# A change to a kernel

A Trainium2 kernel in raw Bass. Each change is traced through the code before it is run; then its result is given, and at the end why.

## The inputs

From the reference program:

~~~python
D_MODEL = 1024
BATCH = 1
SEQ = 1024
DEPTH = 1
DEC_BATCH = 8
DEC_SEQ = 1
PAST_LEN = 8192
PAGE_SIZE = 128
HGRN_HEADS = 8
HGRN_DK = 128
HGRN_F = HGRN_HEADS * HGRN_DK
HGRN_DV = D_MODEL // HGRN_HEADS
HGRN_V = HGRN_HEADS * HGRN_DV
HGRN_CHUNK = 64
LRU_WIDTH = D_MODEL
LRU_BLOCKS = 8
LRU_BW = LRU_WIDTH // LRU_BLOCKS
LRU_C = 8.0
CONV_W = 4
D_FF = 2816
EPS = 1e-6
IN_SPLITS = (HGRN_F, HGRN_F, HGRN_V, HGRN_V, LRU_WIDTH, LRU_WIDTH, D_MODEL, D_MODEL)
IN_WIDTH = HGRN_F * 2 + HGRN_V * 2 + LRU_WIDTH * 2 + D_MODEL * 2
kernel_name = "hgrn2_rglru_gated_macaron_step"
_drawn_inputs = setup_inputs
def setup_inputs(seed: int = 0) -> dict:
    key = jax.random.key(seed)
    ks = jax.random.split(key, 32)
    f32 = jnp.float32
    nrm = lambda k, shape, s: (jax.random.normal(k, shape, f32) * s)
    gain = lambda k, shape: 1.0 + 0.05 * jax.random.normal(k, shape, f32)
    u = jax.random.uniform(ks[20], (DEPTH, LRU_WIDTH), f32, 0.9, 0.999)
    sl = u ** (1.0 / LRU_C)
    lam = jnp.log(sl) - jnp.log1p(-sl)
    return {
        "x_prompt": nrm(ks[0], (BATCH, SEQ, D_MODEL), 1.0),
        "x_sample": nrm(ks[1], (DEC_BATCH, DEC_SEQ, D_MODEL), 1.0),
        "state_hgrn": nrm(ks[2], (DEPTH, DEC_BATCH, HGRN_HEADS, HGRN_DK, HGRN_DV), 0.5),
        "state_lru": nrm(ks[3], (DEPTH, DEC_BATCH, LRU_WIDTH), 0.5),
        "state_conv": nrm(ks[4], (DEPTH, DEC_BATCH, CONV_W - 1, LRU_WIDTH), 1.0),
        "ffn1_norm": gain(ks[5], (DEPTH, D_MODEL)),
        "ffn1_w_gate": nrm(ks[6], (DEPTH, D_MODEL, D_FF), D_MODEL ** -0.5),
        "ffn1_w_up": nrm(ks[7], (DEPTH, D_MODEL, D_FF), D_MODEL ** -0.5),
        "ffn1_w_down": nrm(ks[8], (DEPTH, D_FF, D_MODEL), D_FF ** -0.5),
        "mix_norm": gain(ks[9], (DEPTH, D_MODEL)),
        "w_in": nrm(ks[10], (DEPTH, D_MODEL, IN_WIDTH), D_MODEL ** -0.5),
        "hgrn_lower_bounds": nrm(ks[11], (DEPTH + 1, HGRN_F), 0.1),
        "hgrn_out_norm": gain(ks[12], (DEPTH, HGRN_V)),
        "conv_w": nrm(ks[13], (DEPTH, CONV_W, LRU_WIDTH), CONV_W ** -0.5),
        "conv_b": nrm(ks[14], (DEPTH, LRU_WIDTH), 0.01),
        "lru_w_a": nrm(ks[15], (DEPTH, LRU_BLOCKS, LRU_BW, LRU_BW), LRU_BW ** -0.5),
        "lru_b_a": nrm(ks[16], (DEPTH, LRU_WIDTH), 0.01),
        "lru_w_x": nrm(ks[17], (DEPTH, LRU_BLOCKS, LRU_BW, LRU_BW), LRU_BW ** -0.5),
        "lru_b_x": nrm(ks[18], (DEPTH, LRU_WIDTH), 0.01),
        "lru_lambda": lam,
        "w_a_up": nrm(ks[21], (DEPTH, HGRN_V, D_MODEL), HGRN_V ** -0.5),
        "w_b_up": nrm(ks[22], (DEPTH, LRU_WIDTH, D_MODEL), LRU_WIDTH ** -0.5),
        "w_out": nrm(ks[23], (DEPTH, D_MODEL, D_MODEL), D_MODEL ** -0.5),
        "ffn2_norm": gain(ks[24], (DEPTH, D_MODEL)),
        "ffn2_w_gate": nrm(ks[25], (DEPTH, D_MODEL, D_FF), D_MODEL ** -0.5),
        "ffn2_w_up": nrm(ks[26], (DEPTH, D_MODEL, D_FF), D_MODEL ** -0.5),
        "ffn2_w_down": nrm(ks[27], (DEPTH, D_FF, D_MODEL), D_FF ** -0.5),
        "final_norm": gain(ks[28], (D_MODEL,)),
    }
def setup_inputs(seed=0):
    import zlib
    import numpy as np
    out = dict(_drawn_inputs(seed))
    spreads = {}
    factors = {'hgrn_out_norm': 3.738, 'lru_b_a': 22.194, 'lru_b_x': 8.0, 'ffn2_norm': 3.013}
    for name, (base, spread) in spreads.items():
        noise = np.random.default_rng([zlib.crc32(name.encode()), seed]).standard_normal(out[name].shape)
        drawn = base * np.exp(spread * noise) if base else spread * noise
        out[name] = __import__('jax').numpy.asarray(drawn.astype(out[name].dtype))
    for name, factor in factors.items():
        out[name] = (out[name] * factor).astype(out[name].dtype)
    return out
~~~

## The kernel

This version passes the check below. Parts that the changes do not touch are left out, as marked.

~~~python
from contextlib import ExitStack
import concourse.bass as bass
from concourse import mybir
ALU = mybir.AluOpType
ACT = mybir.ActivationFunctionType
F32 = mybir.dt.float32
F32R = mybir.dt.float32r
BF16 = mybir.dt.bfloat16
U8 = mybir.dt.uint8
P = 128
D = 1024
KT = D // P
SEQ = 1024
DEC = 8
T = SEQ + DEC
NT = 3
TG = T // NT
FT = 2816 // P
PAIRS = FT // 2
HEADS = 8
CHUNK = 64
TILES = SEQ // P
EPS = 1e-6
(G1, GMIX, G2, GFIN, GO, CB, CW0, CW1, CW2, CW3, BA, BX, LAM, LB0, LB1) = range(15)
NVEC = 15
FFN_SLABS = 3 * FT
SLAB_FFN1 = 0
SLAB_A = SLAB_FFN1 + FFN_SLABS
SLAB_MA = SLAB_A + 4 * HEADS
SLAB_B = SLAB_MA + 2 * KT
SLAB_MB = SLAB_B + 2 * KT
SLAB_OUT = SLAB_MB + 2 * KT
SLAB_FFN2 = SLAB_OUT + KT
SLABS = SLAB_FFN2 + FFN_SLABS
class Names(dict):
    def __getattr__(self, name):
        return self[name]
    def __setattr__(self, name, value):
        self[name] = value
def tg(t):
    return slice(t * TG, (t + 1) * TG)
def wait(eng, sem, value):
    if not (isinstance(value, int) and value <= 0):
        eng.wait_ge(sem, value)
def wait_apart(eng, sem, value, passed):
    eng.wait_ge(sem, value)
    eng.sem_inc(passed)
class Slab:
    def __init__(self, first, per, i, c):
        self.number = i * per + (first + c)
        self.pair = i * (per // 2) + (first + c) // 2
        self.buf = (first + c) % 2
def load_slab(sp, k, slab):
    wait(sp, k.slab_ready, slab.number - 1)
    src = k.w_slabs[bass.ds(slab.number, 1)].rearrange("a p c -> p (a c)")
    sp.dma_start(k.raw[slab.buf][:, :], src).then_inc(k.slab_loaded[slab.buf], 16)
def split_hi(act, k, slab, slot):
    act.wait_ge(k.slab_loaded[slab.buf], slab.pair * 16 + 16)
    act.activation(k.w_hi[slot][:, :], k.raw[slab.buf][:, :], ACT.Copy).then_inc(k.slab_hi, 1)
def split_lo(dve, k, slab, slot):
    dve.wait_ge(k.slab_hi, slab.number + 1)
    dve.tensor_tensor(k.w_lo[slot][:, :], k.raw[slab.buf][:, :], k.w_hi[slot][:, :].bitcast(F32),
                      ALU.subtract).then_inc(k.slab_ready, 1)
def weight(k, slot, b):
    cols = slice(b * P, (b + 1) * P)
    return k.w_hi[slot][:, cols], k.w_lo[slot][:, cols]
def three(pe, out, w, x, start, stop):
    (wh, wl), (xh, xl) = w, x
    pe.matmul(out, wh, xh, start=start, stop=False)
    pe.matmul(out, wh, xl, start=False, stop=False)
    return pe.matmul(out, wl, xh, start=False, stop=stop)
def product(pe, k, out, slot, hi, lo, cols, tiles=range(KT)):
    for m in tiles:
        last = three(pe, out, weight(k, slot, m), (hi[:, m, cols], lo[:, m, cols]), m == 0, m == KT - 1)
    return last
def norm_square(act, k, s, t, m):
    n = KT * t + m
    s.x_ready(act, t, m)
    if n >= 4:
        act.wait_ge(s.added, 7 * ((n - 4) // KT) + max((n - 4) % KT, 1))
    act.activation(k.square[n % 4][:, :], k.x[:, m, tg(t)], ACT.Square).then_inc(s.squared, 1)
def norm_rstd(act, k, s, t):
    act.wait_ge(s.mean_ready, t + 1)
    act.activation(k.rstd[:, tg(t)], k.bank[s.bank][:, 0:TG], ACT.Ln, bias=k.eps[:, 0:1]).then_inc(s.ln, 1)
    act.wait_ge(s.ln, t + 1)
    act.activation(k.rstd[:, tg(t)], k.rstd[:, tg(t)], ACT.Exp, scale=-0.5).then_inc(s.rstd_ready, 1)
def norm_hi(act, k, s, t, m):
    if not s.final:
        act.wait_ge(s.h_ready, t * KT + m + 1)
        act.activation(k.h_hi[:, m, tg(t)], k.htmp[m % 4][:, :], ACT.Copy).then_inc(s.h_hi, 1)
def norm_behind_scalar(act, k, s, early=False):
    for m in range(KT):
        norm_square(act, k, s, 0, m)
    for m in range(KT):
        norm_square(act, k, s, 1, m)
        if m == 3:
            norm_rstd(act, k, s, 0)
    norm_hi(act, k, s, 0, 0)
    for m in range(KT):
        if m + 1 < KT:
            norm_hi(act, k, s, 0, m + 1)
        if early and m == KT - 2:
            norm_rstd(act, k, s, 1)
        norm_square(act, k, s, 2, m)
    if s.spill:
        act.dma_start(k.x_dram, k.x[:, :, :].rearrange("p m t -> p (m t)")).then_inc(k.x_spilled, 16)
    if not early:
        norm_rstd(act, k, s, 1)
    for m in range(KT):
        norm_hi(act, k, s, 1, m)
def norm_last_scalar(act, k, s, between=lambda: None):
    norm_rstd(act, k, s, 2)
    between()
    for m in range(KT):
        norm_hi(act, k, s, 2, m)
def norm_first_scalar(act, k, s):
    for m in range(KT):
        norm_square(act, k, s, 0, m)
    split_hi(act, k, Slab(0, 2, 0, 0), 0)
    for m in range(4):
        norm_square(act, k, s, 1, m)
    norm_rstd(act, k, s, 0)
    for m in range(KT):
        norm_hi(act, k, s, 0, m)
        if m < 4:
            norm_square(act, k, s, 1, 4 + m)
    split_hi(act, k, Slab(0, 2, 0, 1), 1)
    for m in range(4):
        norm_square(act, k, s, 2, m)
    norm_rstd(act, k, s, 1)
    for m in range(KT):
        norm_hi(act, k, s, 1, m)
        if m < 4:
            norm_square(act, k, s, 2, 4 + m)
    norm_last_scalar(act, k, s)
def norm_low(eng, k, s, t, m):
    eng.wait_ge(s.h_hi, t * KT + m + 1)
    eng.tensor_tensor(k.h_lo[:, m, tg(t)], k.htmp[m % 4][:, :], k.h_hi[:, m, tg(t)].bitcast(F32),
                      ALU.subtract).then_inc(s.h_lo_pool if on_pool(s, t, m) else s.h_lo, 1)
def on_pool(s, t, m):
    return t >= s.pool_from and m % 2 == 1
def lows(s, t, m, pool):
    return sum(on_pool(s, n // KT, n % KT) == pool for n in range(KT * t + m + 1))
def norm_add(eng, k, s, t, m):
    eng.wait_ge(s.squared, KT * t + m + 1)
    if m > 1:
        eng.wait_ge(s.added, 7 * t + m - 1)
    before = k.square[0] if m == 1 else k.sumsq[t % 2]
    eng.tensor_tensor(k.sumsq[t % 2][:, :], before[:, :], k.square[m % 4][:, :], ALU.add).then_inc(s.added, 1)
def norm_gpsimd(pool, k, s, first=0):
    wait(pool, s.added, 7 * first)
    for t in range(first, NT):
        wait(pool, s.mean_ready, t - 1)
        for m in range(1, KT):
            norm_add(pool, k, s, t, m)
    if not s.final:
        for n in range(KT, NT * KT):
            if on_pool(s, n // KT, n % KT):
                norm_low(pool, k, s, n // KT, n % KT)
def norm_mean(pe, k, s, t):
    pe.wait_ge(s.added, 7 * (t + 1))
    wait(pe, s.ln, t)
    pe.matmul(k.bank[s.bank][:, 0:TG], k.ones_d[:, :], k.sumsq[t % 2][:, :], start=True, stop=True)\
        .then_inc(s.mean_ready, 1)
def norm_ready(pe, s, t):
    pe.wait_ge(s.h_lo, lows(s, t, KT - 1, False))
    if t >= s.pool_from:
        pe.wait_ge(s.h_lo_pool, lows(s, t, KT - 1, True))
def norm_apply(dve, k, s, t, m):
    if m == 0:
        dve.wait_ge(s.rstd_ready, t + 1)
    if s.final:
        dve.scalar_tensor_tensor(k.y[:, m, tg(t)], k.x[:, m, tg(t)], k.vec[:, s.gain, m:m + 1],
                                 k.rstd[:, tg(t)], ALU.mult, ALU.mult).then_inc(s.h_ready, 1)
        return
    n = KT * t + m
    if n >= 4:
        dve.wait_ge(s.h_hi, n - 3)
        former = divmod(n - 4, KT)
        if on_pool(s, *former):
            dve.wait_ge(s.h_lo_pool, lows(s, *former, True))
        else:
            dve.wait_ge(s.h_lo, lows(s, *former, False))
    dve.scalar_tensor_tensor(k.htmp[m % 4][:, :], k.x[:, m, tg(t)], k.vec[:, s.gain, m:m + 1],
                             k.rstd[:, tg(t)], ALU.mult, ALU.mult).then_inc(s.h_ready, 1)
    if m and not on_pool(s, t, m - 1):
        norm_low(dve, k, s, t, m - 1)
    if m == KT - 1 and not on_pool(s, t, m):
        norm_low(dve, k, s, t, m)
def norm_first_vector(dve, k, s, between):
    for m in range(1, KT):
        norm_add(dve, k, s, 0, m)
    for t in range(NT):
        if t < 2:
            split_lo(dve, k, Slab(0, 2, 0, t), t)
        between[t]()
        for m in range(KT):
            norm_apply(dve, k, s, t, m)
def norm_behind_vector(dve, k, s, add):
    norm_apply(dve, k, s, 0, 0)
    for m in range(KT):
        if m + 1 < KT:
            norm_apply(dve, k, s, 0, m + 1)
        add(m)
    for t in (1, 2):
        for m in range(KT):
            norm_apply(dve, k, s, t, m)
def ffn_slot(s, c):
    return (c + s.shift) % 6
def ffn_tensor(pe, k, s):
    def unit(i, f, t, which):
        u = i * 6 + (3 * f + t)
        slot = ffn_slot(s, 2 * f + (which == "up"))
        if which == "gate":
            wait(pe, s.gate_used, u - 1)
            bank, ready = k.bank[(3 * f + t) % 2], s.gate_ready
        else:
            wait(pe, s.hidden, u - 1)
            bank, ready = k.bank[2 + (3 * f + t) % 2], s.up_ready
        product(pe, k, bank[:, 0:TG], slot, k.h_hi, k.h_lo, tg(t)).then_inc(ready, 1)
    def group(i, first=False, last=False):
        for f in range(2):
            if first and f == 0:
                for t in range(NT):
                    norm_ready(pe, s.norm, t)
                    for c, which in enumerate(("gate", "up")):
                        if t == 0:
# ... lines 228 to 230 left out
                        unit(i, f, t, which)
                        if t == 0 and c == s.norm.mean_behind:
                            norm_mean(pe, k, s.norm, 2)
                continue
            for c, which in enumerate(("gate", "up")):
# ... lines 236 to 255 left out
    def ahead(i, last, c):
        if not last:
            split_hi(act, k, Slab(s.first, 6, i, c + 6), ffn_slot(s, c))
        elif s.next_slabs > c:
            split_hi(act, k, Slab(s.first + FFN_SLABS, 0, 0, c), c)
    def silu(i, f, t):
        u = i * 6 + (3 * f + t)
        act.wait_ge(s.gate_ready, u + 1)
        wait(act, s.hidden, u - 2)
        act.activation(k.gate[:, tg(t)], k.bank[(3 * f + t) % 2][:, 0:TG], ACT.Silu).then_inc(s.gate_used, 1)
    def high(i, f, t):
        act.wait_ge(s.hidden, i * 6 + (3 * f + t + 1))
        act.activation(k.hid_hi[:, f, tg(t)], k.hid[(3 * f + t) % 2][:, :], ACT.Copy).then_inc(s.hidden_hi, 1)
# ... lines 269 to 304 left out
def ffn_vector(dve, k, s):
    def ahead(i, last, c):
        if not last:
            split_lo(dve, k, Slab(s.first, 6, i, c + 6), ffn_slot(s, c))
        elif s.next_slabs > c:
            split_lo(dve, k, Slab(s.first + FFN_SLABS, 0, 0, c), c)
    def hidden(i, f, t):
        u = i * 6 + (3 * f + t)
        dve.wait_ge(s.up_ready, u + 1)
        dve.wait_ge(s.gate_used, u + 1)
        wait(dve, s.hidden_hi, u - 1)
        dve.tensor_tensor(k.hid[(3 * f + t) % 2][:, :], k.gate[:, tg(t)], k.bank[2 + (3 * f + t) % 2][:, 0:TG],
                          ALU.mult).then_inc(s.hidden, 1)
    def low(i, f, t):
        dve.wait_ge(s.hidden_hi, i * 6 + (3 * f + t + 1))
        dve.tensor_tensor(k.hid_lo[:, f, tg(t)], k.hid[(3 * f + t) % 2][:, :], k.hid_hi[:, f, tg(t)].bitcast(F32),
                          ALU.subtract).then_inc(s.hidden_lo, 1)
    def group(i, first=False, last=False):
# ... lines 323 to 344 left out
        def add(t, m):
            dve.wait_ge(s.down_ready, i * 24 + (8 * t + m + 1))
            dve.scalar_tensor_tensor(k.x[:, m, tg(t)], k.bank[4 + m % 4][:, 0:TG], 0.5, k.x[:, m, tg(t)],
                                     ALU.mult, ALU.add).then_inc(s.down_used, 1)
# ... lines 349 to 353 left out
        if last:
            norm_behind_vector(dve, k, s.next_norm, lambda m: add(2, m))
            return
        ahead(i, last, 4)
# ... lines 358 to 362 left out
UNITS = 12
V_UNIT = 6
G_UNIT = 9
FIRST = [(c, t) for t in range(NT) for c in (0, 1, 3)] + [(2, t) for t in range(NT)]
def branch_a(engine, first, body):
    first()
    body(1, True, True)
    with engine.Fori(2, HEADS) as j:
        body(j, True, True)
    body(HEADS, False, True)
def mean_banks(proj):
    return (3, 4, 5) if proj else (6, 7, 0)
def a_tensor(pe, k, s):
    def keys(h, n):
        tok = slice(n * P, (n + 1) * P)
        wait(pe, s.kt_used, h * 9 + n)
        pe.transpose(k.bank[4][:, 0:P], k.ke[:, tok], k.ident[:, :]).then_inc(s.kt_ready, 1)
        wait(pe, s.sc_used, h * 8 + n)
        pe.matmul(k.bank[5][:, 0:P], k.ke[:, tok], k.qe[:, tok], start=True, stop=True).then_inc(s.sc_ready, 1)
    def updates(h, n):
        pe.wait_ge(s.kt_used, h * 9 + (n + 1))
        wait(pe, s.u_used, h * 16 + 2 * n)
        for c in range(2):
            rows = slice(c * CHUNK, (c + 1) * CHUNK)
            pe.matmul(k.bank[6 + c][:, 0:P], k.kt[n % 2][rows, :], k.v[rows, n, :], start=True, stop=True)\
                .then_inc(s.u_ready, 1)
    def output(h, n):
        pe.wait_ge(s.state, h * 17 + (2 * n + 2))
        pe.wait_ge(s.sc_used, h * 8 + (n + 1))
        wait(pe, s.o_used, h * 9 + n)
        o = k.bank[3]
        for c in range(2):
            cols = slice(n * P + c * CHUNK, n * P + (c + 1) * CHUNK)
            pe.matmul(o[:, c * CHUNK:(c + 1) * CHUNK], k.s[(2 * n + c) % 4][:, :], k.qe[:, cols],
                      start=c == 0, stop=False, skip_group_check=True)
        pe.matmul(o[:, 0:P], k.v[:, n, :], k.sc[n % 2][:, :], start=False, stop=True, skip_group_check=True)\
            .then_inc(s.o_ready, 1)
# ... lines 400 to 426 left out
            last.then_inc(s.o_ready, 1)
    def means(h, banks):
        pe.wait_ge(s.squared, h * 1 + 1)
        pe.wait_ge(s.kt_used, h * 9 + 9)
        for t in range(NT):
            pe.matmul(k.bank[banks[t]][:, 0:TG], k.ones_h[:, :], k.sq[:, tg(t)], start=True, stop=True)\
                .then_inc(s.mean_ready, 1)
    def turn():
        for n in range(TILES + 1):
            rows = min(P, T - n * P)
            last = pe.transpose(k.bank[(6, 7, 4)[n // 4]][0:rows, (n % 4) * P:(n % 4 + 1) * P],
                                k.f[:, n * P:n * P + rows], k.ident[:, :])
            if n in (3, 7, 8):
                last.then_inc(s.vt_ready, 1)
    def iteration(j, proj, core):
        h = j - 1
        def free(c):
            wait(pe, s.unit_used, j * UNITS + (c - 2))
            return k.bank[c % 3]
        for half in range(12):
            u = half // 2
            if proj:
                c, t = u // 3, u % 3
                if half % 2 == 0:
                    if t == 0:
                        pe.wait_ge(k.slab_ready, Slab(SLAB_A, 4, j, c).number + 1)
                    bank = free(u)
                last = product(pe, k, bank[:, 0:TG], c, k.h_hi, k.h_lo, tg(t),
                               range(4 * (half % 2), 4 * (half % 2) + 4))
                if half % 2:
                    last.then_inc(s.unit_ready, 1)
            if not proj:
                merge_gate_tensor(pe, k, s.merge, 0, u // 3, u % 3, half % 2)
            if core:
                slot(h, half)
        if proj:
            pe.wait_ge(k.slab_ready, Slab(SLAB_A, 4, j, 2).number + 1)
        for c in range(3):
            if proj:
                bank = free(V_UNIT + c)
                product(pe, k, bank[:, 0:TG], 2, k.h_hi, k.h_lo, tg(c), range(0, 4))
            if core and c == 0:
                if not proj:
                    pe.wait_ge(s.merge.gate_used, 4)
                means(h, mean_banks(proj))
            if proj:
                product(pe, k, bank[:, 0:TG], 2, k.h_hi, k.h_lo, tg(c), range(4, 8)).then_inc(s.unit_ready, 1)
        if proj:
            pe.wait_ge(k.slab_ready, Slab(SLAB_A, 4, j, 3).number + 1)
            for t in range(NT):
                bank = free(G_UNIT + t)
                product(pe, k, bank[:, 0:TG], 3, k.h_hi, k.h_lo, tg(t)).then_inc(s.unit_ready, 1)
                if t == 0:
                    pe.wait_ge(s.unit_used, j * UNITS + (V_UNIT + 3))
                    pe.wait_ge(s.ln, h * 3 + 3)
                    turn()
    def first():
        for u, (c, t) in enumerate(FIRST):
            if t == 0:
                pe.wait_ge(k.slab_ready, SLAB_A + c + 1)
            if c == 0:
                norm_ready(pe, s.norm, t)
            wait(pe, s.unit_used, u - 2)
            product(pe, k, k.bank[u % 3][:, 0:TG], c, k.h_hi, k.h_lo, tg(t)).then_inc(s.unit_ready, 1)
            if u == 0:
                norm_mean(pe, k, s.norm, 2)
        pe.wait_ge(s.unit_used, UNITS)
        turn()
    branch_a(pe, first, iteration)
def a_scalar(act, k, s):
    def slot(h, n):
        if 1 <= n < 9:
            m = n - 1
            for c in range(2):
                act.wait_ge(s.u_ready, h * 18 + (2 * m + c + 1))
                if m >= 2:
                    act.wait_ge(s.state, h * 17 + (2 * m - 1))
                act.activation(k.ue[m % 2][:, c, :], k.bank[6 + c][:, 0:P], ACT.Identity,
                               scale=k.el[:, 2 * m + c:2 * m + c + 1]).then_inc(s.u_used, 1)
        if n < 9:
            rows = P if n < 8 else DEC
            act.wait_ge(s.kt_ready, h * 9 + (n + 1))
            if n >= 2:
                act.wait_ge(s.u_ready, h * 18 + 2 * (n - 1))
            act.activation(k.kt[n % 2][0:rows, :], k.bank[4][0:rows, 0:P], ACT.Copy).then_inc(s.kt_used, 1)
    def turned(j):
        for n, bank in enumerate((6, 7, 4)):
            act.wait_ge(s.vt_ready, j * 3 + (n + 1))
            rows, tiles = (P, 4) if n < 2 else (DEC, 1)
            act.activation(k.v[0:rows, 4 * n:4 * n + tiles, :].rearrange("p a d -> p (a d)"),
                           k.bank[bank][0:rows, 0:tiles * P], ACT.Copy).then_inc(s.v_ready, 1)
    def first():
        def read(u):
            c, t = FIRST[u]
            act.wait_ge(s.unit_ready, u + 1)
            to = (k.f, k.q, k.f, k.sg)[c]
            function = (ACT.Sigmoid, ACT.Silu, ACT.Copy, ACT.Silu)[c]
            act.activation(to[:, tg(t)], k.bank[u % 3][:, 0:TG], function).then_inc(s.unit_used, 1)
            if t == 2 and c < 2:
                split_hi(act, k, Slab(SLAB_A, 4, 0, 4 + c), c)
        norm_last_scalar(act, k, s.norm, lambda: read(0))
        for u in range(1, 9):
            read(u)
        act.wait_ge(s.f_ready, 1)
        act.activation(k.b[:, :], k.f[:, 0:SEQ], ACT.Ln).then_inc(s.logf, 1)
        act.wait_ge(s.cum, 1)
        act.activation(k.ke[:, 0:SEQ], k.b[:, :], ACT.Exp, scale=-1.0).then_inc(s.exp_minus, 1)
        act.activation(k.b[:, :], k.b[:, :], ACT.Exp).then_inc(s.exp_plus, 1)
        act.wait_ge(s.ke_ready, 1)
        for u in range(9, 12):
            read(u)
        split_hi(act, k, Slab(SLAB_A, 4, 0, 6), 2)
        turned(0)
        split_hi(act, k, Slab(SLAB_A, 4, 0, 7), 3)
    def iteration(j, proj, core):
        h = j - 1
        for half in range(12):
            u = half // 2
            if proj and half % 2:
                act.wait_ge(s.unit_ready, j * UNITS + (u + 1))
                c, t = u // 3, u % 3
                if c == 0:
                    act.activation(k.f[:, tg(t)], k.bank[t][:, 0:TG], ACT.Sigmoid).then_inc(s.unit_used, 1)
                else:
                    wait(act, s.qe_ready, j * 1)
                    act.activation(k.q[:, tg(t)], k.bank[u % 3][:, 0:TG], ACT.Silu).then_inc(s.unit_used, 1)
                if t == 2:
                    split_hi(act, k, Slab(SLAB_A, 4, j, 4 + c), c)
            if not proj and half % 2:
                if half == 1:
                    act.wait_ge(s.qe_ready, HEADS)
                merge_sigmoid(act, k, s.merge, 0, u // 3, u % 3)
            if core:
                slot(h, half)
        if core:
            act.wait_ge(s.o_used, h * 9 + 9)
            wait(act, s.scaled, h * 1)
            act.activation(k.sq[:, :], k.qe[:, :], ACT.Square).then_inc(s.squared, 1)
        if proj:
            act.wait_ge(s.f_ready, j * 1 + 1)
            act.activation(k.b[:, :], k.f[:, 0:SEQ], ACT.Ln).then_inc(s.logf, 1)
        if core:
            for t in range(NT):
                act.wait_ge(s.mean_ready, h * 3 + (t + 1))
                act.activation(k.sq[:, tg(t)], k.bank[mean_banks(proj)[t]][:, 0:TG], ACT.Ln,
                               bias=k.eps[:, 0:1]).then_inc(s.ln, 1)
        if proj:
            act.wait_ge(s.cum, j * 1 + 1)
            act.activation(k.ke[:, 0:SEQ], k.b[:, :], ACT.Exp, scale=-1.0).then_inc(s.exp_minus, 1)
            act.activation(k.b[:, :], k.b[:, :], ACT.Exp).then_inc(s.exp_plus, 1)
        if core:
            act.wait_ge(s.ln, h * 3 + 3)
            act.activation(k.sq[:, :], k.sq[:, :], ACT.Exp, scale=-0.5).then_inc(s.rstd, 1)
        if proj:
            act.wait_ge(s.ke_ready, j * 1 + 1)
        for c in range(3):
            if proj:
                act.wait_ge(s.unit_ready, j * UNITS + (V_UNIT + c + 1))
                act.activation(k.f[:, tg(c)], k.bank[c][:, 0:TG], ACT.Copy).then_inc(s.unit_used, 1)
            if core and c == 1:
                if isinstance(h, int) and h == 0:
                    act.wait_ge(k.x_spilled, 16)
                wait_apart(act, s.gated, h * 1 + 1, s.act_passed)
                act.activation(k.o_hi[:, bass.ds(h, 1), :].rearrange("p a t -> p (a t)"), k.qe[:, :],
                               ACT.Copy).then_inc(s.out_hi, 1)
        if proj:
            split_hi(act, k, Slab(SLAB_A, 4, j, 6), 2)
            for t in range(NT):
                act.wait_ge(s.unit_ready, j * UNITS + (G_UNIT + t + 1))
                wait(act, s.gated, j * 1)
                act.activation(k.sg[:, tg(t)], k.bank[t][:, 0:TG], ACT.Silu).then_inc(s.unit_used, 1)
                if t == 0:
                    turned(j)
            split_hi(act, k, Slab(SLAB_A, 4, j, 7), 3)
    branch_a(act, first, iteration)
def a_vector(dve, k, s):
    def slot(h, n):
        if n == 0:
            dve.memset(k.s[0][:, :], 0.0).then_inc(s.state, 1)
        if 2 <= n < 10:
            m = n - 2
            dve.wait_ge(s.o_ready, h * 9 + (m + 1))
            dve.tensor_copy(k.qe[:, m * P:(m + 1) * P], k.bank[3][:, 0:P]).then_inc(s.o_used, 1)
        if 1 <= n < 9:
            for c in (2 * (n - 1), 2 * (n - 1) + 1):
                dve.wait_ge(s.u_used, h * 16 + (c + 1))
                dve.wait_ge(s.state, h * 17 + (c + 1))
                dve.scalar_tensor_tensor(k.s[(c + 1) % 4][:, :], k.s[c % 4][:, :], k.el[:, c:c + 1],
                                         k.ue[(n - 1) % 2][:, c % 2, :], ALU.mult, ALU.add).then_inc(s.state, 1)
        if n < 8:
            wait_apart(dve, s.sc_ready, h * 8 + (n + 1), s.dve_passed)
            dve.copy_predicated(k.sc[n % 2][:, :], k.mask[:, :], k.bank[5][:, 0:P]).then_inc(s.sc_used, 1)
        if n in (8, 9):
            q = n - 8
            if q:
                dve.wait_ge(s.u_ready, h * 18 + 17)
            dve.tensor_tensor(k.vm[0:DEC, :, :], k.v[0:DEC, 8:9, :].to_broadcast((DEC, 4, P)),
                              k.ident[0:DEC, 4 * q:4 * q + 4].unsqueeze(2).to_broadcast((DEC, 4, P)),
                              ALU.mult).then_inc(s.vm_ready, 1)
        if n in (9, 10):
            q = n - 9
            dve.wait_ge(s.u_ready, h * 18 + (17 + q))
# ... lines 629 to 639 left out
    def iteration(j, proj, core):
# ... lines 641 to 667 left out
        if core:
# ... lines 669 to 672 left out
            dve.wait_ge(s.scaled, h * 1 + 1)
            dve.tensor_tensor(o, o, k.sg[:, :], ALU.mult).then_inc(s.gated, 1)
            dve.wait_ge(s.out_hi, h * 1 + 1)
            one = bass.ds(h, 1)
# ... lines 677 to 679 left out
        if proj:
# ... lines 681 to 687 left out
            split_lo(dve, k, Slab(SLAB_A, 4, j, 7), 3)
    branch_a(dve, lambda: iteration(0, True, False), iteration)
def a_sync(sp, k, s):
    def slabs(j):
        for c in range(4):
            load_slab(sp, k, Slab(SLAB_A, 4, j, c))
    slabs(0)
    slabs(1)
    a_states(sp, k, s, None, 0)
    slabs(2)
    with sp.Fori(3, HEADS) as j:
        a_states(sp, k, s, j - 3, j - 2)
        slabs(j)
    a_states(sp, k, s, HEADS - 3, HEADS - 2)
def a_states(sp, k, s, store, load):
    if store is not None:
        sp.wait_ge(s.ss_new, store * 8 + 8)
        sp.wait_ge(s.o_ready, store * 9 + 9)
# ... lines 706 to 710 left out
        sp.wait_ge(s.ss_stored, store * 16 + 16)
    if load is not None:
        sp.dma_start(k.ss[:, :, :].rearrange("p b d -> p (b d)"),
                     k.state_hgrn[bass.ds(load, 1)].rearrange("a p c -> p (a c)")).then_inc(s.ss_loaded, 16)
PAIRS_M = KT // 2
def merge_gate_tensor(pe, k, s, i, p, t, half):
    if half == 0:
        if t == 0:
            pe.wait_ge(k.slab_ready, Slab(s.first, 4, i, p).number + 1)
        if isinstance(i, int) and i == 0 and p == 0:
            s.bank_free(pe, t)
        else:
            pe.wait_ge(s.gate_used, i * 6 + (3 * p + t - 2))
    last = product(pe, k, k.bank[t][:, 0:TG], p, k.h_hi, k.h_lo, tg(t), range(4 * half, 4 * half + 4))
    if half:
        last.then_inc(s.gate_ready, 1)
def merge_sigmoid(act, k, s, i, p, t):
    u = i * 6 + (3 * p + t)
    act.wait_ge(s.gate_ready, u + 1)
    wait(act, s.up_used, u - 5)
    act.activation(s.sgt[:, p, tg(t)], k.bank[t][:, 0:TG], ACT.Sigmoid).then_inc(s.gate_used, 1)
    if t == 2:
        split_hi(act, k, Slab(s.first, 4, i, 4 + p), p)
# ... lines 734 to 786 left out
def merge_vector(dve, k, s):
    def pair(i, gates=True, last=False):
# ... lines 789 to 791 left out
        for p in range(2):
# ... lines 793 to 801 left out
            for t in range(NT):
# ... lines 803 to 808 left out
                if not s.spill:
                    dve.wait_ge(s.up_used, u + 1)
                    at = (slice(None), bass.ds(i * 2 + p, 1), tg(t))
                    m = k.m[at].rearrange("p a t -> p (a t)")
                    dve.tensor_tensor(m, m, k.mtb[:, tg(t)], ALU.add).then_inc(s.m_ready, 1)
# ... lines 814 to 823 left out
def m_part(m, t):
    return (slice(None), m, slice(None) if t is None else tg(t)), m + (t or 0) + 1
def m_high(act, k, s, m, t=None):
    at, count = m_part(m, t)
    act.wait_ge(s.merge.gate_ready, 3 * KT)
    act.wait_ge(s.merge.m_ready, 3 * m + (3 if t is None else t + 1))
    act.activation(k.h_hi[at], k.m[at], ACT.Copy).then_inc(s.m_hi, 1)
def m_low(dve, k, s, m, t=None):
    at, count = m_part(m, t)
    dve.wait_ge(s.m_hi, count)
    dve.tensor_tensor(k.h_lo[at], k.m[at], k.h_hi[at].bitcast(F32), ALU.subtract).then_inc(s.m_lo, 1)
def branch_b(engine, body):
    body(0, 0, 0, False)
    body(1, 1, 0, True)
    with engine.Fori(1, KT // 2) as i:
        body(i * 2, 0, i, True)
        body(i * 2 + 1, 1, i, True)
def b_tensor(pe, k, s):
    def gates(j, p, t):
        if t == 0:
            pe.wait_ge(s.conv, j * 8 + 8)
            pe.wait_ge(s.blocks_ready, j * 1 + 1)
        wait(pe, s.gates_used, j * 6 + (2 if t == 2 else 0))
        for c in range(2):
            pe.matmul(k.bank[3 + 2 * c + t % 2][:, 0:TG], k.lw[p][:, c, :], k.xc[:, tg(t)],
                      start=True, stop=True).then_inc(s.gates_ready, 1)
    def block(j, p, i, before):
        for c in range(2):
            pe.wait_ge(k.slab_ready, Slab(SLAB_B, 4, i, 2 * p + c).number + 1)
            for t in range(NT):
                wait(pe, s.unit_used, j * 6 + (3 * c + t - 2))
                product(pe, k, k.bank[t][:, 0:TG], 2 * p + c, k.h_hi, k.h_lo, tg(t)).then_inc(s.unit_ready, 1)
                if before and c == 0:
                    gates(j - 1, 1 - p, t)
# ... lines 858 to 867 left out
def b_gpsimd(pool, k, s):
    def block(j, p):
        wait(pool, s.gates_ready, j * 6 - 6)
        pool.tensor_copy(k.lw[p][:, :, :], k.lru_w[:, :, bass.ds(j, 1), :].rearrange("p a b d -> p (a b) d"))\
            .then_inc(s.blocks_ready, 1)
    pool.wait_ge(k.lru_w_loaded, 16)
    block(0, 0)
    block(1, 1)
    with pool.Fori(1, KT // 2) as i:
        block(i * 2, 0)
        block(i * 2 + 1, 1)
def b_scalar(act, k, s):
    def gates(j, t):
        for c, (dst, bias) in enumerate(((k.rb, BA), (k.ib, BX))):
            wait_apart(act, s.gates_ready, j * 6 + (2 * t + c + 1), s.act_passed)
            act.activation(dst[:, tg(t)], k.bank[3 + 2 * c + t % 2][:, 0:TG], ACT.Sigmoid,
                           bias=k.vec[:, bias, bass.ds(j, 1)]).then_inc(s.gates_used, 1)
    def decay(j):
        wait_apart(act, s.gates_used, j * 6 + 6, s.act_passed)
        act.activation(k.tb[:, :], k.rb[:, :], ACT.Tanh, scale=k.par[:, 2, bass.ds(j, 1)]).then_inc(s.decay, 1)
        act.activation(k.rb[:, :], k.rb[:, :], ACT.Exp, scale=k.par[:, 3, bass.ds(j, 1)]).then_inc(s.decay, 1)
        act.wait_ge(s.decay, j * 3 + 2)
        wait(act, s.out_lo, j * 1)
        act.activation(k.z[:, :], k.rb[:, :], ACT.Square).then_inc(s.decay, 1)
    def root(j):
        act.wait_ge(s.mult2, j * 1 + 1)
        act.activation(k.tb[:, :], k.tb[:, :], ACT.Sqrt).then_inc(s.mult, 1)
    def high(j):
        wait_apart(act, s.ob_ready, j * 1 + 1, s.act_passed)
        act.activation(k.o_hi[:, bass.ds(j, 1), :].rearrange("p a t -> p (a t)"), k.z[:, :], ACT.Copy)\
            .then_inc(s.out_hi, 1)
# ... lines 899 to 928 left out
    def gated(j):
        dve.wait_ge(s.gates_used, j * 6 + 6)
        dve.tensor_tensor(k.ib[:, :], k.ib[:, :], k.xc[:, :], ALU.mult).then_inc(s.gated_in, 1)
    def mult2(j):
        dve.wait_ge(s.decay, j * 3 + 3)
        dve.scalar_tensor_tensor(k.tb[:, :], k.z[:, :], 1.0, k.tb[:, :], ALU.add, ALU.mult).then_inc(s.mult2, 1)
# ... lines 935 to 957 left out
        def old(n):
            return k.conv_s[:, one, n * DEC:(n + 1) * DEC].rearrange("p a b -> p (a b)")
# ... lines 960 to 994 left out
OUT_UNITS = NT * KT
M_PARTS = KT - 1 + NT
def out_unit(n):
    return (n // NT, n % NT) if n < OUT_UNITS // 2 else (KT // 2 + n % 4, (n - OUT_UNITS // 2) // 4)
def out_scalar(act, k, s):
    for c in range(KT // 2):
        act.wait_ge(s.unit_ready, 3 * c + 3)
        split_hi(act, k, Slab(SLAB_OUT, 4, 1, c), c)
    act.wait_ge(s.m_lo, M_PARTS)
    for c in (0, 1):
        split_hi(act, k, Slab(SLAB_FFN2, 6, 0, c), 4 + c)
    norm_behind_scalar(act, k, s.next_norm, early=True)
    norm_last_scalar(act, k, s.next_norm)
def out_vector(dve, k, s):
    def add(n):
        c, t = out_unit(n)
        dve.wait_ge(s.unit_ready, n + 1)
        dve.tensor_tensor(k.x[:, c, tg(t)], k.x[:, c, tg(t)], k.bank[n % 3][:, 0:TG], ALU.add).then_inc(s.unit_used, 1)
# ... lines 1013 to 1024 left out
def out_tensor(pe, k, s):
    for n in range(OUT_UNITS):
        c, t = out_unit(n)
        pe.wait_ge(k.slab_ready, SLAB_OUT + c + 1)
        if c == 0:
            pe.wait_ge(s.m_lo, KT + t)
        wait(pe, s.unit_used, n - 2)
        product(pe, k, k.bank[n % 3][:, 0:TG], c % 4, k.h_hi, k.h_lo, tg(t)).then_inc(s.unit_ready, 1)
        if n in (17, 21):
            norm_mean(pe, k, s.next_norm, (n - 17) // 4)
def params_scalar(act, k, s):
    act.wait_ge(s.arg, 5)
    for dst, n in ((2, 2), (4, 4), (5, 5)):
        act.activation(k.tmp[:, dst, :], k.tmp[:, n, :], ACT.Exp).then_inc(s.exp, 1)
def params_vector(dve, k, s, part):
    lb, oml, c8, neg_c8 = (k.par[:, n, :] for n in range(4))
    mx, x, z, w, e0, e1, q, s2 = (k.tmp[:, n, :] for n in range(8))
    l0, l1, lam = k.vec[:, LB0, :], k.vec[:, LB1, :], k.vec[:, LAM, :]
    def then(ins):
        s.steps += 1
        ins.then_inc(s.arg, 1)
        dve.wait_ge(s.arg, s.steps)
    if part == 0:
        dve.memset(k.eps[:, :], EPS).then_inc(s.eps, 1)
        dve.wait_ge(k.vec_loaded, 16)
        then(dve.tensor_tensor(mx, l0, l1, ALU.max))
        then(dve.tensor_tensor(e0, l0, mx, ALU.subtract))
        then(dve.tensor_tensor(e1, l1, mx, ALU.subtract))
        then(dve.tensor_scalar(x, lam, -1.0, None, ALU.mult))
        then(dve.tensor_tensor(z, x, lam, ALU.min))
    if part == 1:
        dve.wait_ge(s.exp, 3)
        then(dve.tensor_tensor(w, e0, e1, ALU.add))
        then(dve.reciprocal(w, w))
        then(dve.tensor_tensor(lb, e0, w, ALU.mult))
        then(dve.tensor_scalar(oml, lb, -1.0, 1.0, ALU.mult, ALU.add))
        then(dve.tensor_scalar(w, z, 2.0, None, ALU.add))
        then(dve.reciprocal(w, w))
        then(dve.tensor_tensor(z, z, w, ALU.mult))
        then(dve.tensor_tensor(s2, z, z, ALU.mult))
        then(dve.tensor_scalar(q, s2, 1.0 / 17, None, ALU.mult))
    if part == 2:
        for n in (15, 13, 11, 9, 7, 5, 3):
            then(dve.scalar_tensor_tensor(q, q, 1.0 / n, s2, ALU.add, ALU.mult))
        then(dve.scalar_tensor_tensor(q, q, 1.0, z, ALU.add, ALU.mult))
        then(dve.tensor_scalar(x, x, 0.0, 8.0, ALU.max, ALU.mult))
        then(dve.scalar_tensor_tensor(c8, q, 16.0, x, ALU.mult, ALU.add))
        dve.tensor_scalar(neg_c8, c8, -1.0, None, ALU.mult).then_inc(k.par_ready, 1)
def build(nc, x_t, w_slabs, lru_w, vec, state_hgrn, state_lru, state_conv, consts,
          y_out, hgrn_p, hgrn_s, lru_out, conv_p, conv_s):
    k = Names(w_slabs=w_slabs, state_hgrn=state_hgrn, hgrn_p=hgrn_p, hgrn_s=hgrn_s)
    k.x_dram = nc.dram_tensor("x_kept", (P, KT * T), F32, kind="Internal").ap()
    k.m_dram = nc.dram_tensor("m_kept", (KT, P, T), F32, kind="Internal").ap()
    x_t = x_t.rearrange("(m p) t -> p m t", p=P)
    y_out = y_out.rearrange("(m p) t -> p m t", p=P)
    class Region:
        def __init__(self, start, end):
            self.at, self.end = start, end
        def put(self, name, shape, dtype):
            size = {F32: 4, F32R: 4, BF16: 2, U8: 1}[dtype]
            for n in shape[1:]:
                size *= n
            t = nc.alloc_sbuf_tensor_at(name, list(shape), dtype, offset=self.at)
            self.at += (size + 31) // 32 * 32
            assert self.at <= self.end, (name, self.at, self.end)
            return t
    ACTS = KT * T * 4
    fixed = Region(1280, 8704)
    k.vec = fixed.put("vec", [P, NVEC, KT], F32)
    k.par = fixed.put("par", [P, 4, KT], F32)
    k.tmp = fixed.put("tmp", [P, 8, KT], F32)
    k.eps = fixed.put("eps", [P, 1], F32)
    k.consts = fixed.put("consts", [P, 4, P], F32)
    k.ident, k.ones_d, k.ones_h = (k.consts[:, n, :] for n in range(3))
    k.mask = fixed.put("mask", [P, P], U8)
    k.reset = fixed.put("reset", [P, SEQ], BF16)
    k.conv_s = fixed.put("conv_state", [P, KT, 3 * DEC], F32)
    k.conv_so = fixed.put("conv_state_new", [P, KT, 3 * DEC], F32)
    k.conv_po = fixed.put("conv_state_prompt", [P, KT, 3], F32)
    k.h0 = fixed.put("lru_state", [P, KT, DEC], F32)
    k.lru_out = fixed.put("lru_state_new", [P, KT, DEC + 1], F32)
    acts = Region(8704, 8704 + 2 * ACTS)
    k.h_hi = acts.put("h_hi", [P, KT, T], F32R)
    k.h_lo = acts.put("h_lo", [P, KT, T], F32R)
    k.y = Region(8704, 8704 + ACTS).put("y", [P, KT, T], F32)
    second = acts.end
    outs = Region(second, second + 2 * ACTS)
    k.o_hi = outs.put("o_hi", [P, KT, T], F32R)
    k.o_lo = outs.put("o_lo", [P, KT, T], F32R)
    ffn = Region(second, second + 2 * ACTS)
    k.x = ffn.put("x", [P, KT, T], F32)
    k.hid_hi = ffn.put("hid_hi", [P, 2, T], F32R)
    k.hid_lo = ffn.put("hid_lo", [P, 2, T], F32R)
    ring = Region(outs.end, outs.end + 4096 * 14)
    k.raw = [ring.put(f"raw{n}", [P, KT * P], F32) for n in range(2)]
    k.w_hi, k.w_lo = [], []
    for n in range(6):
        if n == 4:
            work = ring.at
        k.w_hi.append(ring.put(f"w_hi{n}", [P, KT * P], F32R))
        k.w_lo.append(ring.put(f"w_lo{n}", [P, KT * P], F32R))
    end = 229344
    r = Region(ring.at, end)
    k.gate = r.put("gate", [P, T], F32)
    k.hid = [r.put(f"hid{n}", [P, TG], F32) for n in range(2)]
    k.rstd = r.put("rstd", [P, T], F32)
    k.htmp = [r.put(f"htmp{n}", [P, TG], F32) for n in range(4)]
    k.square = [r.put(f"square{n}", [P, TG], F32) for n in range(4)]
    k.sumsq = [r.put(f"sumsq{n}", [P, TG], F32) for n in range(2)]
    r = Region(work, end)
    k.f = r.put("f", [P, T], F32)
    k.b = r.put("b", [P, SEQ], F32)
    k.q = r.put("q", [P, T], F32)
    k.v = r.put("v", [P, TILES + 1, P], F32)
    k.ke = r.put("ke", [P, T], F32)
    k.qe = r.put("qe", [P, T], F32)
    k.sg = r.put("sg", [P, T], F32)
    k.ss = r.put("ss", [P, DEC, P], F32)
    k.vm = r.put("vm", [P, 4, P], F32)
    k.el = r.put("el", [P, 24], F32)
    k.s = [r.put(f"s{n}", [P, P], F32) for n in range(4)]
    k.s_out = r.put("s_out", [P, P], F32)
    k.kt = [r.put(f"kt{n}", [P, P], F32) for n in range(2)]
    k.sc = [r.put(f"sc{n}", [P, P], F32) for n in range(2)]
    k.ue = [r.put(f"ue{n}", [P, 2, P], F32) for n in range(2)]
    k.sq = r.put("sq", [P, T], F32)
    r = Region(work, end)
    k.sgt_a = r.put("sgt_a", [P, 2, T], F32)
    k.mt = [r.put(f"mt{n}", [P, T], F32) for n in range(2)]
    r = Region(work, end)
    k.rb = r.put("rb", [P, T], F32)
    k.tb = r.put("tb", [P, T], F32)
    k.ib = r.put("ib", [P, T], F32)
    k.xr = r.put("xr", [P, T + 3], F32)
    k.xc = r.put("xc", [P, T], F32)
    k.yb = [r.put(f"yb{n}", [P, T], F32) for n in range(2)]
    k.z = r.put("z", [P, T], F32)
    k.lw = [r.put(f"lw{n}", [P, 2, P], F32) for n in range(2)]
    tail = end - 2 * T * 4
    assert r.at <= tail
    k.lru_w = Region(end - 2 * KT * P * 4, end).put("lru_w", [P, 2, KT, P], F32)
    r = Region(work, tail)
    k.m = r.put("m", [P, KT, T], F32)
    k.mtb = r.put("mtb", [P, T], F32)
    k.sgt_b = Region(tail, end).put("sgt_b", [P, 2, T], F32)
    with ExitStack() as ctx:
        k.bank = [ctx.enter_context(nc.psum_tensor(f"bank{n}", [P, 512], F32)) for n in range(8)]
        def sem(name):
            return ctx.enter_context(nc.semaphore(name))
        def stage(prefix, names, **fields):
            s = Names(**fields)
            for name in names.split():
                s[name] = sem(f"{prefix}_{name}")
            return s
        k.slab_loaded = [sem("slab_loaded0"), sem("slab_loaded1")]
        for name in ("slab_hi", "slab_ready", "x_spilled", "vec_loaded", "consts_loaded", "lru_w_loaded",
                     "states_loaded", "reset_ready", "par_ready", "stored"):
            k[name] = sem(name)
        x_loaded = [sem(f"x_loaded{n}") for n in range(NT + 1)]
        NORM = "squared added mean_ready ln rstd_ready h_ready h_hi h_lo h_lo_pool"
        FFN = "gate_ready gate_used up_ready hidden hidden_hi hidden_lo down_ready down_used"
        par = stage("par", "arg exp eps", steps=0)
        n1 = stage("n1", NORM, gain=G1, spill=False, final=False, bank=7, pool_from=2, mean_behind=1)
        nm = stage("nm", NORM, gain=GMIX, spill=True, final=False, bank=3, pool_from=1)
        f1 = stage("f1", FFN, first=SLAB_FFN1, next_slabs=4, shift=0, norm=n1, next_norm=nm)
        a = stage("a", "unit_ready unit_used kt_ready kt_used sc_ready sc_used u_ready u_used state o_ready "
                  "o_used ss_new ss_loaded ss_stored pstate_ready pstate_stored vm_ready squared mean_ready ln "
                  "rstd scaled gated out_hi out_lo f_ready logf cum key exp_minus exp_plus el_s el_p ke_s "
                  "ke_ready qe_s qe_ready vt_ready v_ready zeroed act_passed dve_passed", norm=nm)
        ma = stage("ma", "gate_ready gate_used up_ready up_used", first=SLAB_MA, spill=True,
                   stored=[sem("ma_stored0"), sem("ma_stored1")])
        b = stage("b", "unit_ready unit_used conv kept blocks_ready gates_ready gates_used decay mult2 mult "
                  "gated_in driven states ob_ready out_hi out_lo pad act_passed")
        mb = stage("mb", "gate_ready gate_used up_ready up_used m_ready", first=SLAB_MB, spill=False,
                   m_loaded=[sem(f"m_loaded{tile}") for tile in range(KT)])
        n2 = stage("n2", NORM, gain=G2, spill=False, final=False, bank=7, pool_from=1, mean_behind=0)
        o = stage("o", "m_hi m_lo unit_ready unit_used", merge=mb, next_norm=n2,
                  x_loaded=[sem("o_x_loaded0"), sem("o_x_loaded1")])
        a.merge, b.merge, mb.out = ma, mb, o
        n3 = stage("n3", NORM, gain=GFIN, spill=False, final=True, bank=3)
        f2 = stage("f2", FFN, first=SLAB_FFN2, next_slabs=0, shift=4, norm=n2, next_norm=n3)
        def out_done(eng, t, m):
            eng.wait_ge(o.unit_used, 1 + (NT * m + t if m < KT // 2 else OUT_UNITS // 2 + 4 * t + m - KT // 2))
        n1.x_ready = lambda eng, t, m: eng.wait_ge(x_loaded[t + 1 if t else m // 4], 16)
        nm.x_ready = lambda eng, t, m: eng.wait_ge(f1.down_used, (PAIRS - 1) * 24 + 8 * t + m + 1)
        n2.x_ready = out_done
        f1.banks_read = lambda pe: None
        f2.banks_read = lambda pe: pe.wait_ge(o.unit_used, OUT_UNITS)
        n3.x_ready = lambda eng, t, m: eng.wait_ge(f2.down_used, (PAIRS - 1) * 24 + 8 * t + m + 1)
        def ma_banks(pe, t):
            pe.wait_ge(a.unit_used, UNITS * HEADS - 2 + t)
        def ma_branch(pe, tiles):
            pe.wait_ge(a.out_lo, tiles)
        def b_banks(pe):
            pe.wait_ge(ma.gate_used, 3 * KT)
            pe.wait_ge(ma.up_used, 3 * KT)
        def b_memory(eng):
            for n in range(2):
                eng.wait_ge(ma.stored[n], 16 * KT // 2)
            eng.wait_ge(a.ss_stored, 16 * HEADS)
            eng.wait_ge(a.pstate_stored, 16 * HEADS)
        def mb_banks(pe, t):
            pe.wait_ge(b.unit_used, 6 * KT - 2 + t)
        def mb_branch(pe, tiles):
            pe.wait_ge(b.out_lo, tiles)
        ma.bank_free, ma.branch_done, ma.sgt = ma_banks, ma_branch, k.sgt_a
        b.banks_free, b.memory_free = b_banks, b_memory
        mb.bank_free, mb.branch_done, mb.sgt = mb_banks, mb_branch, k.sgt_b
        block = ctx.enter_context(nc.Block())
        @block.sync
        def _(sp):
            sp.dma_start(k.vec[:, :, :], vec).then_inc(k.vec_loaded, 16)
            for t in range(NT):
                if t == 0:
                    for n in range(2):
                        m = slice(4 * n, 4 * n + 4)
                        sp.dma_start(k.x[:, m, tg(t)], x_t[:, m, tg(t)]).then_inc(x_loaded[n], 16)
# ... lines 1242 to 1255 left out
            for c in range(4):
                load_slab(sp, k, Slab(SLAB_MA, 4, 1, c))
            a_states(sp, k, a, HEADS - 1, None)
            with sp.Fori(4, (SLAB_B - SLAB_MA) // 2) as i:
                load_slab(sp, k, Slab(SLAB_MA, 2, i, 0))
# ... lines 1261 to 1284 left out
        def _(act):
# ... lines 1286 to 1297 left out
            ffn_scalar(act, k, f2)
            norm_last_scalar(act, k, n3)
        @block.vector
        def _(dve):
            params_vector(dve, k, par, 0)
            norm_first_vector(dve, k, n1, (lambda: None, lambda: params_vector(dve, k, par, 1),
                                           lambda: params_vector(dve, k, par, 2)))
            ffn_vector(dve, k, f1)
            dve.wait_ge(k.reset_ready, 2)
# ... lines 1307 to 1319 left out
        def _(pool):
            pool.memset(k.reset[:, :], 1.0).then_inc(k.reset_ready, 1)
            pool.wait_ge(k.reset_ready, 1)
            pool.memset(k.reset[:, 0:SEQ:CHUNK], 0.0).then_inc(k.reset_ready, 1)
            norm_gpsimd(pool, k, n1, first=1)
            norm_gpsimd(pool, k, nm)
            b_gpsimd(pool, k, b)
            norm_gpsimd(pool, k, n2)
            norm_gpsimd(pool, k, n3)
        @block.tensor
        def _(pe):
            pe.wait_ge(k.consts_loaded, 16)
            norm_mean(pe, k, n1, 0)
            norm_mean(pe, k, n1, 1)
            ffn_tensor(pe, k, f1)
            a_tensor(pe, k, a)
            merge_tensor(pe, k, ma)
            b_tensor(pe, k, b)
            merge_tensor(pe, k, mb)
            out_tensor(pe, k, o)
            ffn_tensor(pe, k, f2)
            norm_mean(pe, k, n3, 2)
def slabs_of_columns(w):
    n = w.shape[1] // P
    return w.reshape(KT, P, n, P).transpose(2, 1, 0, 3).reshape(n, P, KT * P)
def kernel(**inputs):
# ... lines 1346 to 1349 left out
    def ffn_slabs(n):
        gate, up = (slabs_of_columns(a[f"ffn{n}_w_{w}"][0]) for w in ("gate", "up"))
        down = a[f"ffn{n}_w_down"][0].reshape(FT, P, D)
        order = []
        for i in range(PAIRS):
            for f in (2 * i, 2 * i + 1):
                order += [gate[f], up[f]]
            order += [down[2 * i], down[2 * i + 1]]
        return order
# ... lines 1359 to 1376 left out
    chunk_of = np.arange(P) // CHUNK
    causal = (chunk_of[:, None] == chunk_of[None, :]) & (np.arange(P)[:, None] <= np.arange(P)[None, :])
    arrays = {
        "x_t": np.ascontiguousarray(np.concatenate([a["x_prompt"][0], a["x_sample"][:, 0]]).T),
# ... lines 1381 to 1393 left out
    args = [nc.dram_tensor(n, v.shape, mybir.dt.from_np(v.dtype), kind="ExternalInput").ap()
            for n, v in arrays.items()]
    args += [nc.dram_tensor(n, shape, F32, kind="ExternalOutput").ap() for n, shape in outs.items()]
# ... lines 1397 to 1400 left out
    return (
        np.ascontiguousarray(y[:SEQ])[None],
        np.ascontiguousarray(y[SEQ:])[:, None],
        r["hgrn_p"][None, None],
        lru[None, :1],
        np.ascontiguousarray(r["conv_p"].transpose(2, 1, 0)).reshape(1, 1, 3, D),
        np.ascontiguousarray(r["hgrn_s"].reshape(HEADS, P, DEC, P).transpose(2, 0, 1, 3))[None],
        lru[None, 1:],
        np.ascontiguousarray(r["conv_s"].reshape(P, KT, 3, DEC).transpose(3, 2, 1, 0)).reshape(1, DEC, 3, D),
    )
~~~

## The check

Each version is built for the chip and then run in the instruction-level simulator with its race detector on. The run must end, and the outputs must be finite and agree with the reference within bounds. A version can fail by a data race, a semaphore race, a deadlock, NaN or inf, wrong values, a read of memory that it has not written, or a refusal by the build. The simulator fills memory that was never written with NaN and refuses most reads of bytes that still belong to an earlier tile.

## Change 1, to the kernel above

~~~diff
--- before.py
+++ after.py
@@ -108,22 +108,22 @@
         norm_rstd(act, k, s, 1)
     for m in range(KT):
         norm_hi(act, k, s, 1, m)
-def norm_last_scalar(act, k, s, between=lambda: None):
+def norm_last_scalar(act, k, s, between=lambda m: None):
     norm_rstd(act, k, s, 2)
-    between()
     for m in range(KT):
+        between(m)
         norm_hi(act, k, s, 2, m)
 def norm_first_scalar(act, k, s):
     for m in range(KT):
         norm_square(act, k, s, 0, m)
     split_hi(act, k, Slab(0, 2, 0, 0), 0)
-    for m in range(4):
+    norm_rstd(act, k, s, 0)
+    for m in range(2):
         norm_square(act, k, s, 1, m)
-    norm_rstd(act, k, s, 0)
     for m in range(KT):
         norm_hi(act, k, s, 0, m)
-        if m < 4:
-            norm_square(act, k, s, 1, 4 + m)
+        if m < KT - 2:
+            norm_square(act, k, s, 1, 2 + m)
     split_hi(act, k, Slab(0, 2, 0, 1), 1)
     for m in range(4):
         norm_square(act, k, s, 2, m)
@@ -524,8 +524,11 @@
             act.activation(to[:, tg(t)], k.bank[u % 3][:, 0:TG], function).then_inc(s.unit_used, 1)
             if t == 2 and c < 2:
                 split_hi(act, k, Slab(SLAB_A, 4, 0, 4 + c), c)
-        norm_last_scalar(act, k, s.norm, lambda: read(0))
-        for u in range(1, 9):
+        def between(m):
+            for u in {0: (0, 1), 4: (2,)}.get(m, ()):
+                read(u)
+        norm_last_scalar(act, k, s.norm, between)
+        for u in range(3, 9):
             read(u)
         act.wait_ge(s.f_ready, 1)
         act.activation(k.b[:, :], k.f[:, 0:SEQ], ACT.Ln).then_inc(s.logf, 1)
@@ -1135,10 +1138,10 @@
     k.f = r.put("f", [P, T], F32)
     k.b = r.put("b", [P, SEQ], F32)
     k.q = r.put("q", [P, T], F32)
+    k.sg = r.put("sg", [P, T], F32)
     k.v = r.put("v", [P, TILES + 1, P], F32)
     k.ke = r.put("ke", [P, T], F32)
     k.qe = r.put("qe", [P, T], F32)
-    k.sg = r.put("sg", [P, T], F32)
     k.ss = r.put("ss", [P, DEC, P], F32)
     k.vm = r.put("vm", [P, 4, P], F32)
     k.el = r.put("el", [P, 24], F32)
~~~

### Trace

1. The diff in order.
- `norm_last_scalar`: `between` takes `m` and runs before each `norm_hi(...,2,m)`.
- `norm_first_scalar`: `norm_rstd(0)` moves ahead of all t=1 squares. Two squares follow it, and six run inside the `norm_hi(0,m)` loop (`squared`, `added`, `mean_ready`, `ln`, `square[0..3]`, bank 7).
- `a_scalar.first`: reads 0 and 1 come before `norm_hi(2,0)`, read 2 before `norm_hi(2,4)`, and the rest start at 3 (banks 0..2, `unit_ready`, `unit_used`, `f`, `q`, `sg`).
- `build`: `sg` moves in front of `v`, so `sg`, `v`, `ke` and `qe` get new addresses.

2. Does the earlier `norm_rstd(0)` starve? It waits `mean_ready` >= 1. PE issues `norm_mean(0)` after `added` >= 7. DVE makes those seven adds in `norm_first_vector`, needing `squared` up to 8, all issued before. Square n=7 waits `added` >= max(3,1)=3, which needs `squared` 4. DVE's `split_lo` of slab 0 follows the adds and waits `slab_hi` 1, issued earlier. No cycle here.

3. Do the t=1 squares cover every m, and are their slots free? Before the loop come m=0,1 (n=8,9). Inside, `if m < KT - 2` gives `2 + m` = 2..7, so each appears once.
- n=8 waits `added` 4: add (0,4) has read slot 0.
- n=11 waits 7.
- n=12, at loop m=2, waits 7+max(0,1)=8, Pool's add (1,1), which needs `squared` 10: n=9 is already issued.
- n=15 waits 10, add (1,3), needing `squared` 12; n=11 supplies it.
- n=16 waits 7+4=11, needing `squared` 13.

Every wait is met by an earlier square. `norm_hi(0,m)` needs DVE applies that depend on `rstd_ready` 1, `h_hi` and `h_lo`, never on t=1 squares.

4. Can bank 7 be overwritten under the Ln? `norm_mean(1)` keeps `wait(pe, s.ln, t)` = 1, so the read of bank 7 ends first. `sumsq[0]` for t=2 is guarded by Pool's wait on `mean_ready` 1. `eps` is written by the DVE memset in `params_vector` part 0. The Act-side wait, if explicit, is in left-out lines outside `norm_first_scalar`; the move inside that function cannot put Ln ahead of it.

5. Other callers of `norm_last_scalar`: the default is now `lambda m: None`, matching `between(m)`. `norm_first_scalar`, `out_scalar` and the n3 call pass nothing. The only passed function takes `m`.

6. Are all twelve units read in order? `{0: (0, 1), 4: (2,)}`, then `range(3, 9)`, then `range(9, 12)`: 0..11 once each, ascending. FIRST[0..2] are (0,0), (1,0), (3,0), so no moved read has t==2 and no `split_hi` moves. `unit_used` keeps its increment order on one engine.

7. Can reads 1 and 2 deadlock against the t=2 norm? Read 1 needs `unit_ready` 2 and read 2 needs 3. PE: u=0 product, then `norm_mean(2)` needing `added` 21 and `ln` 2, then u=1 and u=2. Act issued all t=2 squares and `norm_rstd(1)` in `norm_behind_scalar`, so those values arrive. u=1 and u=2 call no `norm_ready`, and `wait(unit_used, u-2)` is at most 0. u=3 is the first to want t=1 and `unit_used` 1; it lies after u=2. No PE step up to u=2 needs any `norm_hi(2,m)`.

8. u=2 also waits `slab_ready` SLAB_A+4. That is the split of slab A+3, done by `ahead` with `next_slabs=4`. In `ffn_vector`, the last group returns right after `norm_behind_vector`, and `ahead(...,4)` is beyond that return. Some calls are left out, but none can follow the t=2 applies inside that group; the printed start of `a_vector` is `iteration(0, ...)`, whose visible split is slab 7. So slab A+3 is low-split before the t=2 applies as far as printed lines show. The Act side of `ffn_scalar` is left out, but it precedes `norm_last_scalar`.

9. Addresses. `ACTS`=33024; `outs.end`=140800; `work`=140800+8192+32768=181760. Ring tail: `w_hi4` 181760, `w_lo4` 185856, `w_hi5` 189952, `w_lo5` 194048..198144. Norm set: `gate` 198144..202272, `hid` ..205024, `rstd` 205024..209152, `htmp` 209152..214656. New a set: `f` 181760..185888, `b` ..189984, `q` ..194112, `sg` 194112..198240, `v` ..202848, `ke` ..206976, `qe` ..211104. `ss` still starts at 211104, so everything later is unmoved and the total is equal.

10. Does read 2 now hit live bytes while the t=2 norm runs? It writes `sg` columns 0..343, 194112..195488, inside `w_lo5` only. The old position, 206976, would have struck `rstd`. `w_lo5` is last read by PE in the FFN down products; the Trainium skill's TensorE page states matmuls complete in program order, and read 2 waits `unit_ready` 3. Read 1 writes `q` 189984..191360 in `w_hi5`, closed by `unit_ready` 2. Neither touches `rstd` or `htmp`.

11. Later writes over norm buffers. Read 8 writes `sg` up to 198240, over 96 bytes of `gate`; it waits `unit_ready` 9, past u=6's `norm_ready(2)`, which DVE reaches only after its last `hidden`. `ke` (Exp) covers `hid`'s tail and part of `rstd`: it follows `cum`, which DVE gives after its applies. `qe` now covers `rstd`, `htmp0` and part of `htmp1`, which Pool reads at (2,5). Its first writer is left out, but it consumes `q`, whose t=2 part came from u=7, after u=6 and so behind `h_lo_pool`. Act's reads of `htmp` end before read 3. `v` is written in `turned(0)`, after `ke_ready`.

12. Does the following stage collide? `sgt_a` ends at 190016, over `f`, `b` and 32 bytes of `q`, as `qe_ready` HEADS guards against DVE's reads, and the `vt_ready` waits in `turned` against PE's transposes of `f`. `mt0` 190016..194144 and `mt1` ..198272 now cover `sg`. DVE reads `sg` in the `gated` multiply, then waits `out_hi`, which Act raises after waiting `gated`; so that read is finished before any later DVE write. The exact `mt` writes are left out. `v`'s overlap with `mt1` shrinks to 32 bytes. Branch B's buffers come later still, with `lw` and `lru_w` against unmoved tensors.

13. Weighing. No count, slot or address examined leaves an opening. The riskiest new access is read 2 into `sg` over `w_lo5` between t=2 norm steps, closed by `act.wait_ge(s.unit_ready, u + 1)`. What remains uncertain is the left-out DVE lines touching `qe` and `mt`. The forecast is a pass.

Verdict before the run: it passes the check (chance of passing: 89 in 100).

### Result

The version passed the check.

## Why change 1 passed

A near version failed with a data race:

~~~text
RaceCondition: Single-core race (core 0)
READ(rstd_86) without proper synchronization with prior op WRITE(sg_103) which is Activation instruction #313, but this READ is only synchronized with Activation instructions through #311.
Prior Instruction I-870 : ACT Activation wait:S[a_unit_ready]>=3 out=[dt.float32@sg_103_set:[[1032, 128], [1, 344]]] in=[dt.float32@bank2_set:[[512, 128], [1, 344]], 0, 1, 0] func=ActivationFunctionType.Silu  update:S[a_unit_used]++1
[cut]
~~~

From that version to this one:

~~~diff
--- before.py
+++ after.py
@@ -1139,8 +1139,8 @@
     k.b = r.put("b", [P, SEQ], F32)
     k.q = r.put("q", [P, T], F32)
+    k.sg = r.put("sg", [P, T], F32)
     k.v = r.put("v", [P, TILES + 1, P], F32)
     k.ke = r.put("ke", [P, T], F32)
     k.qe = r.put("qe", [P, T], F32)
-    k.sg = r.put("sg", [P, T], F32)
     k.ss = r.put("ss", [P, DEC, P], F32)
     k.vm = r.put("vm", [P, 4, P], F32)
~~~

It could most easily have broken where `{0: (0, 1), 4: (2,)}` moves read 2 ahead of `norm_hi(2, 4)`. By then Act has waited `h_ready` only for applies up to (2,3), so later DVE applies may still be reading `rstd`.

The line `k.sg = r.put("sg", ...)`, now before `k.v`, keeps this right. Read 2 writes bytes 194112..195488, inside `w_lo5`, whose last FFN use precedes the products that raise `unit_ready` to 3.

In the near version `sg` stood after `qe`, at 206976. The same write covered 206976..208352, and `rstd` columns 688..1031 start at 207776.

The message names exactly this: a Silu into `sg` from bank 2 with `a_unit_ready>=3`, against a read of `rstd`. The reader is not named. It is likely the DVE apply (2,4) or (2,5): both follow `norm_low` (2,2), whose wait `h_hi` >= 19 reaches only `norm_hi(2, 2)`. Apply (2,6) is ordered, because it follows `norm_low` (2,4), whose wait `h_hi` >= 21 reaches `norm_hi(2, 4)`, issued after read 2.

The original kernel had `sg` at that same address. It was protected because read 2 followed all eight `norm_hi`, the last of which waits `h_ready` >= 24.

The deciding rule comes from the code's address map and the message: tensors placed over the same bytes need a wait between one engine's write and another engine's access.

The trace in hindsight. The forecast was right. Step 10 decided it, including that the old address "would have struck `rstd`", which the near run confirms.

Step 11 overstates one overlap: "`qe` now covers `rstd`". In fact `qe` starts at 206976 and `rstd` spans 205024..209152, so only its last 2176 bytes are covered.

Steps 4, 8, 11 and 12 rested partly on left-out lines: the `eps` wait, the split of slab A+3, the first writer of `qe` and the `mt` writes. The pass settles these doubts for the simulator only; the chip was not run.

To carry over. When an activation is moved earlier into another stage's tail, compute the byte range of its output against every buffer that stage still reads, and find the wait covering the reads not yet done at the new position.
